# A change to a kernel

A Trainium2 kernel in Tile. Each change is traced through the code before it is run; then its result is given, and at the end why.

## The inputs

From the reference program:

~~~python
D_MODEL = 1024
BATCH = 1
SEQ = 512
DEPTH = 2
GRID_W = 64
HEAD_DIM = 64
A_HEADS = 8
A_KV_HEADS = 2
B_HEADS = 8
B_KV_HEADS = 2
C_HEADS = D_MODEL // HEAD_DIM
Q_BLOCK = 128
WINDOW = 128
NA_KH = 8
NA_KW = 16
MEM_TOKENS = 256
MEM_HEADS = 4
MEM_HEAD_DIM = D_MODEL // MEM_HEADS
D_FF = 256 * ((8 * D_MODEL // 3 + 255) // 256)
ROPE_THETA = 10000.0
LN_EPS = 1e-5
RMS_EPS = 1e-6
ALPHA = (2.0 * DEPTH) ** 0.25
BETA = (8.0 * DEPTH) ** -0.25
N_EVEN = (DEPTH + 1) // 2
N_ODD = DEPTH // 2
A_Q = A_HEADS * HEAD_DIM
A_KV = A_KV_HEADS * HEAD_DIM
B_Q = B_HEADS * HEAD_DIM
B_KV = B_KV_HEADS * HEAD_DIM
AB_IN = A_Q + 2 * A_KV + B_Q + 2 * B_KV
AB_OUT = (A_HEADS + B_HEADS) * HEAD_DIM
AB_SPLITS = [A_Q, A_Q + A_KV, A_Q + 2 * A_KV, A_Q + 2 * A_KV + B_Q, A_Q + 2 * A_KV + B_Q + B_KV]
C_WIDTH = C_HEADS * HEAD_DIM
kernel_name = "hybrid_axial_window_neighbourhood_encoder"
_drawn_inputs = setup_inputs
def setup_inputs(seed: int = 0) -> dict:
    key = jax.random.key(seed)
    ks = jax.random.split(key, 20)
    nrm = jax.random.normal
    f32 = jnp.float32
    d_sc = D_MODEL ** -0.5
    return {
        "x": nrm(ks[0], (BATCH, SEQ, D_MODEL), f32),
        "mem": nrm(ks[1], (BATCH, MEM_TOKENS, D_MODEL), f32),
        "ln_g": 1.0 + 0.02 * nrm(ks[2], (DEPTH, 4, D_MODEL), f32),
        "ln_b": 0.02 * nrm(ks[3], (DEPTH, 4, D_MODEL), f32),
        "ffn_w_gate": nrm(ks[4], (DEPTH, 2, D_MODEL, D_FF), f32) * d_sc,
        "ffn_w_up": nrm(ks[5], (DEPTH, 2, D_MODEL, D_FF), f32) * d_sc,
        "ffn_w_down": nrm(ks[6], (DEPTH, 2, D_FF, D_MODEL), f32) * (D_FF ** -0.5) * BETA,
        "ab_w_in": nrm(ks[7], (N_EVEN, D_MODEL, AB_IN), f32) * d_sc,
        "ab_w_out": nrm(ks[8], (N_EVEN, AB_OUT, D_MODEL), f32) * (AB_OUT ** -0.5) * BETA,
        "ab_q_gain": 1.0 + 0.02 * nrm(ks[9], (N_EVEN, HEAD_DIM), f32),
        "ab_k_gain": 1.0 + 0.02 * nrm(ks[10], (N_EVEN, HEAD_DIM), f32),
        "ab_sink": 0.5 * nrm(ks[11], (N_EVEN, B_HEADS), f32),
        "c_w_in": nrm(ks[12], (N_ODD, D_MODEL, 3 * C_WIDTH), f32) * d_sc,
        "c_w_out": nrm(ks[13], (N_ODD, C_WIDTH, D_MODEL), f32) * (C_WIDTH ** -0.5) * BETA,
        "c_rpb": 0.1 * nrm(ks[14], (N_ODD, C_HEADS, 2 * NA_KH - 1, 2 * NA_KW - 1), f32),
        "mem_w_q": nrm(ks[15], (DEPTH, D_MODEL, D_MODEL), f32) * d_sc,
        "mem_w_kv": nrm(ks[16], (DEPTH, D_MODEL, 2 * D_MODEL), f32) * d_sc,
        "mem_w_o": nrm(ks[17], (DEPTH, D_MODEL, D_MODEL), f32) * d_sc * BETA,
    }
def setup_inputs(seed=0):
    import zlib
    import numpy as np
    out = dict(_drawn_inputs(seed))
    spreads = {}
    factors = {'ab_q_gain': 8.0, 'ab_k_gain': 8.0, 'ab_sink': 8.0, 'c_rpb': 8.0}
    for name, (base, spread) in spreads.items():
        noise = np.random.default_rng([zlib.crc32(name.encode()), seed]).standard_normal(out[name].shape)
        drawn = base * np.exp(spread * noise) if base else spread * noise
        out[name] = __import__('jax').numpy.asarray(drawn.astype(out[name].dtype))
    for name, factor in factors.items():
        out[name] = (out[name] * factor).astype(out[name].dtype)
    return out
~~~

## The kernel

This version passes the check below. Parts that the changes do not touch are left out, as marked.

~~~python
import heapq
import math
from contextlib import ExitStack
import numpy as np
import concourse.bass as bass
import concourse.tile as tile
from concourse import mybir
from concourse._compat import with_exitstack
from concourse.masks import make_identity
F32 = mybir.dt.float32
F32R = mybir.dt.float32r
BF16 = mybir.dt.bfloat16
I32 = mybir.dt.int32
AF = mybir.ActivationFunctionType
ALU = mybir.AluOpType
AX = mybir.AxisListType
P = 128
ADDED = (2, 4)
D = 1024
S = 512
NT = S // P
KB = D // P
DFF = 2816
MEM = 256
GRID_W = 64
ROWS = S // GRID_W
ALPHA = 4.0 ** 0.25
LN_EPS = 1e-5
RMS_EPS = 1e-6
BIG = 1e30
C_BLOCKS = [(0, 24, 0), (8, 32, 1), (24, 32, 1), (40, 24, 2)]
BIAS_W = 32
BIAS_L, BIAS_R = 8, 8
class Op:
    __slots__ = ("engine", "ns", "call", "deps", "users", "wait", "ready", "end", "frees", "index", "rank", "dma")
class Space:
    def __init__(self, bufs):
        self.free = [0.0] * bufs
        self.queue = []
        self.next = 0
class Recorder:
    def __init__(self, graph, name):
        self.graph, self.name = graph, name
    def __getattr__(self, method):
        return lambda *args, **kw: self.graph.record(self.name, method, args, kw)
class Graph:
    LATENCY = {"tensor": 55.0, "vector": 36.0, "scalar": 36.0, "gpsimd": 85.0, "sync": 60.0}
    PATIENT = ("vector", "scalar")
    ENGINES = ("tensor", "vector", "scalar", "gpsimd", "sync")
    def __init__(self, tc):
        self.tc, self.nc = tc, tc.nc
        self.ops, self.spaces, self.tiles = [], {}, {}
        for e in self.ENGINES:
            setattr(self, e, Recorder(self, e))
        self.banks, self.after = None, None
    def tile(self, pool, shape, dtype, tag, name, bufs):
        space = self.spaces.setdefault(tag, Space(bufs))
        t = pool.tile(shape, dtype, tag=tag, name=name, bufs=bufs)
        key = t[:].tensor.name
        info = {"space": space, "users": set(), "log": [], "bank": pool is self.banks}
        self.tiles[key] = info
        space.queue.append(info)
        return t
    @staticmethod
    def extent(ap):
        dims = [list(d) for d in ap.ap]
        step = abs(dims[0][0]) or 1
        p0, lo = divmod(ap.offset, step)
        inner = [d for d in dims[1:] if d[1] > 1 and d[0] != 0]
        lo += sum(d[0] * (d[1] - 1) for d in inner if d[0] < 0)
        inner = sorted((abs(d[0]), d[1]) for d in inner)
        size = 1
        while inner and inner[0][0] <= size:
            size += inner[0][0] * (inner[0][1] - 1)
            inner.pop(0)
        runs = [lo]
        for stride, n in inner:
            runs = [r + stride * i for r in runs for i in range(n)]
        if len(runs) > 16:
            runs, size = [min(runs)], max(runs) + size - min(runs)
        return p0, p0 + dims[0][1], tuple((r, r + size) for r in sorted(runs))
    @staticmethod
    def cost(engine, method, out, ins, kw):
        n = 1
        for d in (out if method != "tensor_reduce" else ins[0]).ap[1:]:
            n *= d[1]
        wide = any(z.space == bass.MemoryType.PSUM for z in ins + [out]) if engine != "sync" else False
        if method == "dma_start":
            return max(n * out.ap[0][1] * 4 / 300.0, 600.0) if engine == "sync" else 600.0
        if engine == "tensor":
            return max((n + 32) / 2.4, 110)
        small = sum(1 for z in ins if z.ap[-1][1] == 1 and n > 1)
        if engine == "vector":
            if method in ("tensor_copy", "tensor_scalar") and not wide:
                n = n / 2
            return n / 0.96 + 152 + 60 * (small > 0) + 83 * ("accum_out" in kw)
        if engine == "scalar":
            return n / 1.2 + (165 if wide else 195) + 95 * small + 190 * ("accum_out" in kw)
        return n * {"tensor_scalar": 2.85, "memset": 0.9}.get(method, 2.2) + {"memset": 60}.get(method, 180)
    def record(self, engine, method, args, kw):
        kw = dict(kw)
        aps = [z for z in list(args) + list(kw.values()) if hasattr(z, "tensor")]
        outs = [kw[k] for k in ("out", "accum_out") if k in kw]
        if "out" not in kw:
            outs.insert(0, args[0])
# ... lines 106 to 113 left out
        if self.after and engine in self.after[1]:
            op.deps.add(self.after[0])
        for z, writes in [(z, False) for z in ins] + [(z, True) for z in outs]:
            info = self.tiles.get(z.tensor.name)
            if info is None:
                continue
            p0, p1, runs = self.extent(z)
            opens = writes and kw.get("start", False)
            keep = []
            for q, w, a0, a1, other in info["log"]:
# ... lines 124 to 135 left out
    def emit(self):
# ... lines 137 to 148 left out
        def release(op, t):
            op.ready = max(op.ready, t)
            op.wait -= 1
            if op.wait == 0:
                heapq.heappush(heaps[op.engine], (op.ready, op.rank, op.index, op))
        def grant(space):
            while space.next < len(space.queue) and space.free:
                info = space.queue[space.next]
                space.next += 1
                if info["users"]:
                    t = heapq.heappop(space.free)
                    for op in info["users"]:
                        release(op, t)
        def arrive(e):
            while heaps[e] and heaps[e][0][0] <= now[e]:
                _, rank, i, op = heapq.heappop(heaps[e])
                heapq.heappush(ready[e], (rank, i, op))
# ... lines 166 to 172 left out
        while done < len(self.ops):
# ... lines 174 to 199 left out
            now[e] = t + op.ns
            late = {"sync": 2600.0, "tensor": 165.0}.get(e, 5000.0 if op.dma else 0.0)
            end = now[e] + late
            done += 1
            for u in op.users:
                release(u, now[e] if e == u.engine and not op.dma else end + self.LATENCY[u.engine])
            touched = set()
            for info in op.frees:
                info["left"] -= 1
                info["at"] = max(info.get("at", 0.0), end)
                if info["left"] == 0:
                    heapq.heappush(info["space"].free, info["at"] + 60.0)
                    touched.add(info["space"])
            for space in touched:
                grant(space)
class Kernel:
    def __init__(self, ctx, tc, a, out):
        self.tc, self.a, self.out = tc, a, out
        self.nc = Graph(tc)
        pool = lambda name, bufs, **kw: ctx.enter_context(tc.tile_pool(name=name, bufs=bufs, **kw))
        self.cst = pool("cst", 1)
        self.big = pool("big", 1)
        self.t2p = pool("t2p", 1)
        self.slp = pool("slp", 1)
        self.sm = pool("sm", 8)
        self.psp = self.nc.banks = pool("psp", 8, space=bass.MemoryType.PSUM)
        self.dram = pool("dram", 1, space=bass.MemoryType.DRAM)
        self.n = 0
        self.keep = False
    def name(self, s):
        self.n += 1
        return f"{s}_{self.n}"
    BUFS = {"t2": 14, "slab": 31, "a": 3, "d": 2, "t": 3}
    def tile(self, pool, shape, dt, tag, bufs=None):
        return self.nc.tile(pool, shape, dt, tag, self.name(tag), bufs or self.BUFS.get(tag, 1))
    def t2(self, dt=F32R, shape=(P, 512)):
        return self.tile(self.t2p, list(shape), dt, "t2")
    def slab(self, dt=F32R, shape=(P, 1024)):
        return self.tile(self.slp, list(shape), dt, "slab")
    def pair(self):
        z = self.slab(F32R, (P, 2, 512))
        return z[:, 0, :], z[:, 1, :]
    def ps(self, tag):
        return self.tile(self.psp, [P, 512], F32, tag)
    def small(self, n, tag, bufs=8):
        return self.tile(self.sm, [P, n], F32, tag, bufs)
    def split(self, src, hi, lo, scale=None):
        nc = self.nc
        if scale is None:
            nc.scalar.copy(hi, src)
            nc.vector.tensor_tensor(out=lo, in0=src, in1=hi.bitcast(F32), op=ALU.subtract)
        else:
            nc.scalar.activation(hi, src, AF.Copy, scale=scale)
            nc.vector.scalar_tensor_tensor(
                out=lo, in0=src, scalar=scale, in1=hi.bitcast(F32), op0=ALU.mult, op1=ALU.subtract
            )
    def mm3(self, ps, st, mv, first, last, **kw):
        mm = self.nc.tensor.matmul
        mm(ps, st[0], mv[0], start=first, stop=False, **kw)
        mm(ps, st[0], mv[1], start=False, stop=False, **kw)
        mm(ps, st[1], mv[0], start=False, stop=last, **kw)
    def wide(self, raw, shape, added=False):
        nc = self.nc
        hi, lo = self.slab(F32R, (P, *shape)), self.slab(F32R, (P, *shape))
        nc.scalar.copy(hi, raw)
        if added:
            nc.scalar.activation(lo, raw, AF.Copy, scale=-1.0)
            nc.gpsimd.dma_start(out=lo, in_=raw, accum_op=ALU.add)
        else:
            nc.vector.tensor_tensor(out=lo, in0=raw, in1=hi.bitcast(F32), op=ALU.subtract)
        return hi, lo
    def weights(self, srcs, shape, added=False):
        raw = self.slab(F32, (P, *shape))
        for part, src in srcs:
            self.nc.sync.dma_start(out=part(raw), in_=src)
        return self.wide(raw, shape, added)
    def w_block(self, w, r0, nr, c0, nc_, added=False):
        src = w[r0 : r0 + nr * P, c0 : c0 + nc_].rearrange("(k p) f -> p k f", p=P)
        return self.weights([(lambda r: r, src)], (nr, nc_), added)
    def w_cols(self, w, c0, added=False):
        return [self.w_block(w, 512 * i, 4, c0, 256, added) for i in range(2)]
    def w_cols512(self, w, c0, added=False):
        return [self.w_block(w, 256 * i, 2, c0, 512, added) for i in range(4)]
    def w_rows(self, w, r0, c0=None, added=False):
        if c0 is not None:
            hi, lo = self.w_block(w, r0, 2, c0, 512, added)
            return [(hi[:, b], lo[:, b]) for b in range(2)]
        got = [self.w_block(w, r0 + P * b, 1, 0, D, added) for b in range(2)]
        return [(hi[:, 0], lo[:, 0]) for hi, lo in got]
    def w_rows_pairs(self, w, r0, c0=None, added=False):
        def block(b, n, cols):
            srcs = []
            for s in range(2):
                r = r0 + 256 * s + 64 * b
                srcs.append(
                    (lambda z, s=s: z[64 * s : 64 * s + 64], w[r : r + 64 * n, cols].rearrange("(b p) f -> p b f", p=64))
                )
            return self.weights(srcs, (n, cols.stop - cols.start), added)
        if c0 is None:
            return [(hi[:, 0], lo[:, 0]) for hi, lo in (block(b, 1, slice(0, D)) for b in range(2))]
        return block(0, 2, slice(c0, c0 + 512))
    def rsqrt(self, sums, n, tag, mean, eps):
        nc = self.nc
        y = self.small(n, tag + "y")
        nc.vector.tensor_scalar(y, sums, mean, eps, ALU.mult, ALU.add)
        nc.gpsimd.tensor_tensor(out=y, in0=y, in1=self.nhalf[:, :n], op=ALU.pow)
        return y
    def to_features(self, t):
# ... lines 308 to 310 left out
        for q in range(2):
# ... lines 312 to 317 left out
            if self.keep:
                if t % 2 == 0:
                    self.quarters[q, t // 2] = self.slab(F32, (P, 4, 256))
                nc.scalar.copy(self.quarters[q, t // 2][:, :, (t % 2) * P : (t % 2) * P + P], ps.rearrange("p (k n) -> p k n", k=4))
    def mix(self, dst, x, y, op, engine="vector"):
        getattr(self.nc, engine).tensor_tensor(out=dst, in0=x, in1=y, op=op)
        return dst
    def mixed_features(self):
        b, quarter = self.quarters, lambda: self.slab(F32, (P, 4, 256))
        t1 = self.mix(quarter(), b[0, 1], b[0, 0], ALU.subtract)
        t2 = self.mix(quarter(), b[1, 1], t1, ALU.subtract)
        part = lambda k, n: [z[:, 4 * k : 4 * k + 4, 256 * n : 256 * n + 256] for z in (self.xh, self.xl)]
        self.right = {1: part(0, 0), 2: part(1, 0), 3: part(1, 1)}
        self.right[6] = self.wide(t2, (4, 256))
        self.right[5] = self.wide(t1, (4, 256))
        t3 = self.mix(b[0, 1], b[1, 1], b[0, 1], ALU.subtract)
        self.right[7] = self.wide(t3, (4, 256))
        t4 = self.mix(b[1, 0], b[1, 0], t2, ALU.subtract)
        self.right[4] = part(0, 1)
        self.split(t4, *self.right[4])
    def xT(self, k, lo, hi):
        return self.xh[:, k, lo:hi], self.xl[:, k, lo:hi]
    def load_ln(self, i):
        got = []
        for name in ("ln_g", "ln_b"):
            z = self.slab(F32)
            self.nc.gpsimd.dma_start(out=z, in_=self.a[name][i : i + 1, :].broadcast_to([P, D]))
            got.append(z)
        return got
    def layer_norm(self, t, st, gb):
        nc = self.nc
        g, b = gb
        x = self.x[t]
        nmu = self.small(1, "nmu")
        nc.vector.tensor_scalar(nmu, st[:, 0:1], st[:, 1:2], -1.0 / D, ALU.add, ALU.mult)
        var = self.small(1, "var")
        nc.scalar.activation(self.junk, x, AF.Square, bias=nmu, scale=1.0, accum_out=var)
        y = self.slab(F32)
        nc.vector.scalar_tensor_tensor(out=y, in0=x, scalar=nmu, in1=g, op0=ALU.add, op1=ALU.mult)
        r = self.rsqrt(var, 1, "ln", 1.0 / D, LN_EPS / ALPHA**2)
        nc.vector.scalar_tensor_tensor(out=x, in0=y, scalar=r, in1=b, op0=ALU.mult, op1=ALU.add)
    def down_bank(self, acts, wts, t, h, coef, tag="d"):
        ps = self.ps(tag)
        for i, (act, w) in enumerate(zip(acts, wts)):
            self.mm3(ps, [z[:, t * P : (t + 1) * P] for z in act], w, i == 0, i == len(acts) - 1)
        v = self.x[t][:, h * 512 : (h + 1) * 512]
        self.nc.vector.scalar_tensor_tensor(out=v, in0=ps, scalar=coef, in1=v, op0=ALU.mult, op1=ALU.add)
    def down(self, acts, wts, coef, ln=None):
        nc = self.nc
        n = len(acts)
        for t in range(NT):
            st = self.small(2, "st") if ln else None
            for h in range(2):
                ps = self.ps("d")
                for i in range(n):
                    a = [z[:, t * P : (t + 1) * P] for z in acts[i]]
                    w = [z[:, h * 512 : (h + 1) * 512] for z in wts[i]]
                    self.mm3(ps, a, w, i == 0, i == n - 1)
                v = self.x[t][:, h * 512 : (h + 1) * 512]
                acc = {"accum_out": st[:, h : h + 1]} if ln else {}
                nc.vector.scalar_tensor_tensor(out=v, in0=ps, scalar=coef, in1=v, op0=ALU.mult, op1=ALU.add, **acc)
            if ln:
                self.layer_norm(t, st, ln["gb"])
                self.keep = ln["keep"]
                if ln["last"]:
                    dst = self.out.rearrange("(r c) d -> c r d", c=GRID_W)[16 * t : 16 * t + 16]
                    nc.sync.dma_start(out=dst, in_=self.x[t])
                else:
                    self.to_features(t)
    def project(self, w, b, ps, lo, hi):
        for k in range(KB):
            st = [z[:, k % 4, b * P : (b + 1) * P] for z in w[k // 4]]
            self.mm3(ps[:, lo:hi], st, self.xT(k, lo, hi), k == 0, k == KB - 1)
    def gated(self, pg, pu, n=512, dst=None):
        nc = self.nc
        sg = self.t2(F32)
        nc.scalar.activation(sg[:, :n], pg, AF.Silu)
        if dst is None:
            nc.vector.tensor_tensor(out=sg[:, :n], in0=pu, in1=sg[:, :n], op=ALU.mult)
        else:
            halves = lambda z: z[:, :n].rearrange("p (s n) -> p s n", s=2)
            nc.vector.tensor_tensor(out=dst, in0=halves(pu), in1=halves(sg), op=ALU.mult)
        return sg
# ... lines 401 to 429 left out
    def hidden(self, wg, wu, c0, dst):
        nc = self.nc
        w = {}
        for name, z, r in (("11", wg, 0), ("21", wu, 0), ("22", wu, 512), ("12", wg, 512)):
            w[name] = self.slab(F32, (P, 4, 256))
            nc.sync.dma_start(out=w[name], in_=z[r : r + 512, c0 : c0 + 256].rearrange("(k p) f -> p k f", p=P))
        shape, new = (4, 256), lambda: self.slab(F32, (P, 4, 256))
        left = {1: self.wide(w["11"], shape, 1 in ADDED)}
        s1 = self.mix(new(), w["21"], w["22"], ALU.add)
        left[2] = self.wide(w["12"], shape, 2 in ADDED)
        s2 = self.mix(new(), s1, w["11"], ALU.subtract)
        left[6] = self.wide(s2, shape, 6 in ADDED)
        left[5] = self.wide(s1, shape, 5 in ADDED)
        s3 = self.mix(w["21"], w["11"], w["21"], ALU.subtract)
        left[7] = self.wide(s3, shape, 7 in ADDED)
        s4 = self.mix(s2, w["12"], s2, ALU.subtract)
        left[3] = self.wide(s4, shape, 3 in ADDED)
        left[4] = self.wide(w["22"], shape, 4 in ADDED)
        def product(m, ps, first):
            for b in range(2):
                for k in range(4):
                    st = [z[:, k, b * P : (b + 1) * P] for z in left[m]]
                    mv = [z[:, k, :] for z in self.right[m]]
                    self.mm3(ps[:, b * 256 : b * 256 + 256], st, mv, first and b == k == 0, k == 3, skip_group_check=True)
        pa, pb, pc = self.ps("a"), self.ps("a"), self.ps("a")
        v, u, y = (self.t2(F32) for _ in range(3))
        flat = lambda z: z.rearrange("p b n -> p (b n)")
        product(1, pa, True)
# ... lines 458 to 474 left out
    def split_pair(self, z):
        hi, lo = self.pair()
        if len(z.shape) == 3:
            self.split(z, *(y.rearrange("p (s n) -> p s n", s=z.shape[1]) for y in (hi, lo)))
        else:
            self.split(z, hi, lo)
        return hi, lo
    def down_fast(self, h1, h2, w, r1, r2, coef, u2):
# ... lines 483 to 486 left out
        def mix(dst, x, y, op):
            nc.vector.tensor_tensor(out=dst, in0=x, in1=y, op=op)
            return dst
        bs = {}
        for name, r, c in (("11", r1, 0), ("12", r1, 512), ("22", r2, 512), ("21", r2, 0)):
            z = self.slab(F32, (P, 2, 512))
            nc.sync.dma_start(out=z, in_=w[r : r + 256, c : c + 512].rearrange("(b p) f -> p b f", p=P))
            bs[name] = z
        wide = lambda z: self.wide(z, (2, 512))
        left, right = {}, {}
        left[1] = self.split_pair(a11)
        right[1] = wide(bs["11"])
        t1 = mix(self.slab(F32, (P, 2, 512)), bs["12"], bs["11"], ALU.subtract)
        t2 = mix(self.slab(F32, (P, 2, 512)), bs["22"], t1, ALU.subtract)
        t3 = mix(bs["12"], bs["22"], bs["12"], ALU.subtract)
        s1 = mix(self.t2(F32), a21, a22, ALU.add)
        s2 = mix(self.t2(F32), s1, a11, ALU.subtract)
        left[6], right[6] = self.split_pair(s2), wide(t2)
        hh, hl = wide(h2.rearrange("p s b n -> p s (b n)"))
        left[2], left[4] = (hh[:, 0], hl[:, 0]), (hh[:, 1], hl[:, 1])
        right[2] = wide(bs["21"])
        t4 = mix(bs["21"], bs["21"], t2, ALU.subtract)
        left[5], right[5] = self.split_pair(s1), wide(t1)
        s3 = mix(self.t2(F32), a11, a21, ALU.subtract)
        left[7], right[7] = self.split_pair(s3), wide(t3)
        s4 = mix(self.t2(F32), a12, s2, ALU.subtract)
        left[3], right[3] = self.split_pair(s4), wide(bs["22"])
        right[4] = wide(t4)
# ... lines 515 to 517 left out
        if first:
            u2 = self.slab(F32, (P, 2, 512))
        into = {
            1: lambda b: u2[:, b], 6: lambda b: u2[:, b], 2: lambda b: x[b][:, n1], 5: lambda b: x[2 + b][:, n2],
# ... lines 522 to 524 left out
        for m, tag in ((1, "d"), (6, "t"), (2, 1), (5, "t"), (7, "d"), (3, 5), (4, 7)):
            for b in range(2):
# ... lines 527 to 533 left out
                if m == 1 and first:
                    nc.scalar.activation(v, ps, AF.Copy, scale=coef)
                else:
                    nc.vector.scalar_tensor_tensor(out=v, in0=ps, scalar=coef, in1=v, op0=ALU.mult, op1=ALU.add)
        return u2
    def ffn(self, i, ln_i, last, aside=None):
        nc = self.nc
        wg, wu, wd = (self.a[n][i] for n in ("ffn_w_gate", "ffn_w_up", "ffn_w_down"))
        coef, u2 = 0.5 / ALPHA, None
        for g in range(4):
            h1, h2 = (self.slab(F32, (P, 2, 2, 256)) for _ in range(2))
            if g == 0:
                self.ffn_by_tokens(wg, wu, i == 0, h1)
                self.mixed_features()
            else:
                self.hidden(wg, wu, 256 * g, h1)
            self.hidden(wg, wu, 1024 + 256 * g, h2)
            u2 = self.down_fast(h1, h2, wd, 256 * g, 1024 + 256 * g, coef, u2)
            if g == 0 and aside:
                nc.after = [op for op in nc.ops if op.dma][-1], {"sync"}
                aside()
                nc.after = None
        for t, h in ((0, 1), (2, 0), (2, 1), (1, 1), (3, 0), (3, 1)):
            v = self.x[t][:, h * 512 : (h + 1) * 512]
            nc.gpsimd.tensor_tensor(out=v, in0=v, in1=u2[:, t % 2], op=ALU.add)
        acts, ws = [], []
        for g in range(8, 11):
            both = self.hidden(wg, wu, 256 * g, self.slab(F32, (P, 2, 2, 256)))
            acts += [self.split_pair(both[:, :, b]) for b in range(2)]
            if g == 9:
                continue
            rows = [8] if g == 8 else [9, 10]
            gb = self.load_ln(ln_i) if g == 10 else None
            ws = [z for r in rows for z in self.w_rows(wd, 256 * r)]
            self.down(acts, ws, coef, {"gb": gb, "last": last, "keep": i == 1} if g == 10 else None)
            acts = []
    def transposed(self, parts):
        ps = self.ps("t")
        for lo, n, src in parts:
            self.nc.tensor.transpose(ps[:, lo : lo + n], src, self.ident[:n, :n])
        return ps
    def split_t2(self, ps, lo=0, hi=512, scale=None):
        h, l = self.pair()
        self.split(ps[:, lo:hi], h[:, lo:hi], l[:, lo:hi], scale)
        return h, l
    def normalise(self, u, r, on_vector):
        if on_vector and u.shape[1] > 256:
            return self.nc.vector.tensor_scalar(u, u, r, None, ALU.mult)
        engine = self.nc.vector if on_vector else self.nc.gpsimd
        engine.tensor_tensor(out=u, in0=u, in1=r.broadcast_to(list(u.shape)), op=ALU.mult)
    def softmax(self, u, rows, mn, lo, n, sums=None, on_vector=False):
        nc = self.nc
        l = self.small(1, "l")
        nc.scalar.activation(u[:rows, :n], sums if sums is not None else u[:rows, :n], AF.Exp, bias=mn[:rows], scale=-1.0, accum_out=l[:rows])
        nc.vector.reciprocal(l[:rows], l[:rows])
        self.normalise(u[:rows, lo:n], l[:rows], on_vector)
    def rope(self, src, n_heads, tab, t, dst):
# ... lines 591 to 593 left out
        c = cs[:, 0:1, :].broadcast_to([P, n_heads, 64])
        tmp = self.t2(F32)
        sv = src.rearrange("p (h d) -> p h d", d=64)
        tv = tmp[:, :w].rearrange("p (h d) -> p h d", d=64)
        for half in range(2):
# ... lines 599 to 601 left out
            )
        m = self.t2(F32)
        mv = m[:, :w].rearrange("p (h d) -> p h d", d=64)
        nc.vector.tensor_tensor(out=mv, in0=sv, in1=c, op=ALU.mult)
# ... lines 606 to 608 left out
    def rms(self, ps, n_heads):
        nc = self.nc
        w = n_heads * 64
        sq = self.t2(F32)
        nc.scalar.activation(sq[:, :w], ps, AF.Square)
        sums = self.small(8, "rh")[:, :n_heads]
        nc.vector.tensor_reduce(out=sums, in_=sq[:, :w].rearrange("p (h d) -> p h d", d=64), axis=AX.X, op=ALU.add)
        r = self.rsqrt(sums, n_heads, f"rms{n_heads}", 1.0 / 64, RMS_EPS)
# ... lines 617 to 623 left out
    def padded(self):
        tiles = [self.slab(F32R, (P, NT, 2, P)) for _ in range(2)]
        for z in tiles:
            self.nc.gpsimd.memset(z.bitcast(F32), 0.0)
        return tiles
    def mixer_ab(self, ln_i, last):
        nc, a = self.nc, self.a
        w_in, w_out = a["ab_w_in"], a["ab_w_out"]
        room = []
        def halves():
            if not room:
                z = self.slab(F32, (P, 2, 512))
                room.extend([z[:, 0, :], z[:, 1, :]])
            return room.pop(0)
        nc.after = [op for op in nc.ops if op.engine == "sync"][-1], {"sync"}
        tabs = {}
        for name, gain in (("q", "ab_q_gain"), ("k", "ab_k_gain"), ("b", None)):
            tab = halves()
            tab = tab.rearrange("p (t d) -> p t d", t=NT)
            src = a["rope_1d"] if gain is None else a["rope_2d"]
            for t in range(NT):
                nc.sync.dma_start(out=tab[:, t, :], in_=src.rearrange("(r c) d -> c r d", c=GRID_W)[16 * t : 16 * t + 16])
            if gain:
                gn = self.small(128, "gain", 1)
                nc.sync.dma_start(out=gn[:, 0:64], in_=a[gain][0:1, :].broadcast_to([P, 64]))
                for h in range(2):
                    nc.sync.dma_start(
                        out=gn[:, 64 + 32 * h : 96 + 32 * h],
                        in_=a[gain][0:1, 32 - 32 * h : 64 - 32 * h].broadcast_to([P, 32]),
                    )
                for t in range(NT):
                    nc.gpsimd.tensor_tensor(out=tab[:, t, :], in0=tab[:, t, :], in1=gn, op=ALU.mult)
            tabs[name] = tab
        nsink = self.small(8, "nsink", 1)
        nc.sync.dma_start(out=nsink, in_=a["ab_sink"][0:1, :].broadcast_to([P, 8]))
        nc.vector.tensor_scalar(nsink, nsink, -1.0, None, ALU.mult)
        nc.after = None
        def proj(ps, t, w, ks=range(KB)):
            for k in ks:
                st = self.xT(k, t * P, (t + 1) * P)
                mv = [z[:, k % 2, :] for z in w[k // 2]]
                self.mm3(ps, st, mv, k == 0, k == KB - 1)
            return ps
        def pairs(z, s=None):
            v = z.rearrange("p (pr s d) -> p s pr d", s=2, d=64)
            return v if s is None else v[:, s]
        def value(src, vp, t, n=1):
            dst = []
            for z in vp:
                v = z[:, t].rearrange("p v c -> p (v c)")
                dst.append(bass.AP(v.tensor, v.offset, [list(v.ap[0]), [256, n], [192, 2], [1, 64]]))
            self.split(src.rearrange("p (t v c) -> p t v c", t=n, v=2), *dst)
        def by_rows(z, natural):
            return z.rearrange("p (c r) -> p r c", r=ROWS) if natural else z
        def queries(tiles, pr, natural):
            ps = self.transposed([(t * P, P, tiles[t][:, pr * P : (pr + 1) * P]) for t in range(NT)])
            both = self.pair()
            for s, z in enumerate(both):
                own, other = slice(64 * s, 64 * s + 64), slice(64 - 64 * s, 128 - 64 * s)
                shape = lambda y: y.rearrange("p (r c) -> p r c", r=ROWS) if natural else y
                src = by_rows(ps[own], natural)
                nc.scalar.activation(shape(z[own]), src, AF.Copy, scale=-0.125)
                nc.vector.scalar_tensor_tensor(
                    out=shape(z[other]), in0=src, scalar=-0.125, in1=shape(z[own].bitcast(F32)), op0=ALU.mult, op1=ALU.subtract
                )
            return both
        def keys(tile_, natural):
            got = []
            for s in range(2):
                ps = self.transposed([(t * P, P, tile_[:, t, s].rearrange("p c d -> p (c d)")) for t in range(NT)])
                both = self.pair()
                shape = lambda y: y.rearrange("p (r c) -> p r c", r=ROWS) if natural else y
                self.split(by_rows(ps, natural), *(shape(z) for z in both))
                got.append(both)
            return got
        w0, w1 = self.w_cols512(w_in, 0), self.w_cols512(w_in, 512)
        qa, qb, va = [halves() for _ in range(NT)], [halves() for _ in range(NT)], self.padded()
        ka, kb = (self.slab(F32, (P, NT, 2, 2, 64)) for _ in range(2))
        for cg, t in ((0, 0), (0, 1), (0, 2), (1, 0), (0, 3), (1, 1), (1, 2), (1, 3)):
            ps = proj(self.ps("a"), t, w1 if cg else w0)
# ... lines 704 to 710 left out
        def scores(q, k, t, lo, n):
            ps = self.ps("a")
            for i in range(2):
                nc.tensor.matmul(ps[:, :n], q[:, t * P : (t + 1) * P], k[i][:, lo : lo + n], start=i == 0, stop=i == 1)
            return ps
        def weights_a(pr, s):
            if s == 0:
                q[0] = queries(qa, pr, False)
            p = {}
            for t in range(NT):
                ps = scores(q[0][s], kA[s], t, 0, S)
                mn = self.small(1, "mn")
                nc.vector.tensor_reduce(out=mn, in_=ps, axis=AX.X, op=ALU.min)
                u = self.t2(F32)
                self.softmax(u, P, mn, 0, S, sums=ps, on_vector=t == 0)
                for kk in range(NT):
                    p[t, kk] = u[:, kk * P : (kk + 1) * P]
            return p
        def weights_b(pr, s):
            if s == 0:
                q[0] = queries(qb, pr, True)
            p = {}
            for t in range(NT):
                b0, b1 = max(t - 1, 0), min(t + 2, NT)
                n = (b1 - b0) * P
                ps = scores(q[0][s], kB[s], t, b0 * P, n)
                u = self.t2(F32)
                head = nsink[:, s * 4 + pr : s * 4 + pr + 1]
                nc.gpsimd.tensor_copy(u[:, 0:1], head)
                mn = self.small(1, "mn")
                m0 = (b0 - t + 1) * P
                nc.vector.tensor_tensor_reduce(
                    out=u[:, 1 : 1 + n], in0=ps[:, :n], in1=self.band[:, m0 : m0 + n], scale=1.0, scalar=head,
                    op0=ALU.add, op1=ALU.min, accum_out=mn,
                )
                self.softmax(u, P, mn, 1, 1 + n)
                for kk in range(b0, b1):
                    p[t, kk] = u[:, 1 + (kk - b0) * P : 1 + (kk - b0 + 1) * P]
            return p
        def turned(p):
            got = []
            for kk in range(NT):
                ts = [t for t in range(NT) if (t, kk) in p]
                pt = self.transposed([(t * P, P, p[t, kk]) for t in ts])
                lo, hi = ts[0] * P, (ts[-1] + 1) * P
                got.append((lo, hi, [z[:, lo:hi] for z in self.split_t2(pt, lo, hi)]))
            return got
        def attend(po, s, pts, vp):
            for kk, (lo, hi, pt) in enumerate(pts):
                v = [z[:, kk, s, :] for z in vp]
                self.mm3(po[:, lo:hi], v, pt, s == 0 and kk == 0, s == 1 and kk == NT - 1, skip_group_check=True)
        w2 = self.w_cols512(w_in, 1024)
        vt, vt_, qb_ = self.t2(F32), [], {}
        def last_columns(t, half):
            if half == 0:
                qb_[t] = self.ps("d")
            ps = proj(qb_[t], t, w2, range(4 * half, 4 * half + 4))
            if half == 1:
                self.rope(ps[:, 0:256], 4, tabs["b"], t, pairs(qb[t], 1))
                self.rope(ps[:, 256:384], 2, tabs["b"], t, kb[:, t])
                nc.scalar.copy(vt[:, t * P : (t + 1) * P], ps[:, 384:512])
        def values_turned():
            ps = self.transposed([(t * P, P, vt[:, t * P : (t + 1) * P]) for t in range(NT)])
            vt_.append(self.t2(F32))
            nc.scalar.copy(vt_[0].rearrange("p (r c) -> p r c", r=ROWS), by_rows(ps, True))
        def values_b():
            value(self.transposed([(t * P, P, vt_[0][:, t * P : (t + 1) * P]) for t in range(NT)]), vb, 0, NT)
        def share(h, t):
            self.down_bank(acts[:4], [[z[:, b] for z in wa[h][b0]] for b0 in range(2) for b in range(2)], t, h, 1.0 / ALPHA)
        def half_rows(h):
            wa[h] = [self.w_rows_pairs(w_out, 128 * b, 512 * h) for b in range(2)]
# ... lines 782 to 797 left out
        for n, (f, v, pr, s) in enumerate(heads):
# ... lines 799 to 804 left out
            if s == 1:
                if n < 8:
                    acts.append(self.split_t2(po))
                else:
# ... lines 809 to 812 left out
                    acts.append((h, l))
            for g in aside.get(n, []):
                g()
        gb = self.load_ln(ln_i)
        ws = [z for b in range(2) for z in self.w_rows_pairs(w_out, 512 + 128 * b)]
        self.down(acts[4:], ws, 1.0 / ALPHA, {"gb": gb, "last": last, "keep": False})
    def bias_tables(self):
        g = self.a["rpb_g"]
        row = ROWS * (BIAS_L + BIAS_R + 31)
        self.bias = []
        for head in range(16):
            z = self.tile(self.dram, [P, BIAS_W * ROWS], F32, f"bias{head}")
            src = bass.AP(g.tensor, g.offset + head * ROWS * row + 15 * ROWS, [[row, ROWS], [-ROWS, 16], [1, BIAS_W * ROWS]])
            self.nc.sync.dma_start(out=z.rearrange("(c r) f -> r c f", r=ROWS), in_=src)
            self.bias.append(z)
    def mixer_c(self, ln_i, last):
        nc, a = self.nc, self.a
        w_in, w_out = a["c_w_in"], a["c_w_out"]
        ends = [self.slab(F32R, (P, KB, P)) for _ in range(2)]
        def values(grp, t):
            if t == 0:
                wv[0] = self.w_cols(w_in, 2 * D + 256 * grp)
                vp[grp] = [self.slab(F32R, (P, 2, 4, 2, 64)) for _ in range(2)]
                if grp == 0:
                    for dst, lo in ((slice(64, 128), 0), (slice(0, 64), 448)):
# ... lines 838 to 846 left out
        def queries(pair, first=False):
# ... lines 848 to 850 left out
            for lo, hi in [(0, 128), (128, 256), (256, 512)] if first else [(0, 512)]:
                self.project(wq[0], pair % 2, ps, lo, hi)
            parts = self.t2(), self.t2()
            self.split(ps, *parts, scale=-0.125)
            qs[pair] = self.pair()
            for s, z in enumerate(qs[pair]):
                for i, part in enumerate(parts):
                    nc.sync.dma_start(
                        out=z[64 * i : 64 * i + 64].bitcast(F32), in_=part[64 * s : 64 * s + 64].bitcast(F32)
                    )
        def keys(pair, first=False):
# ... lines 862 to 864 left out
            for lo, hi in [(0, 256), (256, 512)] if first else [(0, 512)]:
                self.project(wk[0], pair % 2, ps, lo, hi)
            parts = self.t2(), self.t2()
            self.split(ps, *parts)
            ks[pair] = [self.pair() for _ in range(2)]
            for s, both in enumerate(ks[pair]):
                for z, part in zip(both, parts):
                    for i in range(2):
                        nc.sync.dma_start(
                        out=z[64 * i : 64 * i + 64].bitcast(F32), in_=part[64 * s : 64 * s + 64].bitcast(F32)
                    )
        def biases(pair):
            table, inner = self.t2(F32), self.t2(F32)
            got = []
            for s in range(2):
                tab = table[:, s * 256 : s * 256 + 256]
                nc.gpsimd.dma_start(out=tab, in_=self.bias[2 * pair + s])
                outer = self.t2(F32)
                dst = [outer[:, 0:192], inner[:, s * 256 : s * 256 + 256], outer[:, 192:384]]
                for i, off in enumerate((64, 0, 0)):
# ... lines 885 to 893 left out
        def weights_of(pair):
            got = []
            for q, k, table in zip(qs.pop(pair), ks.pop(pair), biases(pair)):
                both = [self.t2(F32), self.t2(F32)]
                nc.gpsimd.memset(both[0][:, 0:64], 0.0)
                nc.gpsimd.memset(both[1][:, 448:512], 0.0)
                l = self.small(4, "l4")
                us = []
                for t, (kc, w, kind) in enumerate(C_BLOCKS):
# ... lines 903 to 921 left out
        def turned(us):
            pts = []
            for u in us:
                part = lambda t, j: u[t][:, j * P : (j + 1) * P]
                banks = [
                    [part(0, 1), part(1, 0), part(1, 1), part(2, 0)],
                    [part(2, 1), part(3, 0), part(0, 0), part(3, 1)],
                ]
                got = [self.split_t2(self.transposed([(i * P, P, z) for i, z in enumerate(bank)])) for bank in banks]
                pts.append(got)
            return pts
        def attend(pts, pair):
            pos = [self.ps("d") for _ in range(2)]
            for s, po in enumerate(pos):
                for j in range(4):
                    dst = po[:, j * P : j * P + 256] if j < 3 else po.rearrange("p (c n) -> p c n", c=4)[:, 0:4:3]
                    v = vp[pair // 2][j // 2][:, j % 2, 2 * (pair % 2) + s].rearrange("p z c -> p (z c)")
                    for i, z in enumerate(pts[s][j // 2]):
# ... lines 940 to 943 left out
                        )
            o = self.t2(F32)
            for s, po in enumerate(pos):
                y = o[64 * s : 64 * s + 64]
# ... lines 948 to 950 left out
        def share(n):
            h, t = divmod(n, 4)
            if t == 0:
                wo[h] = [z for r in range(2) for z in self.w_rows(w_out, 256 * r, 512 * h)]
            self.down_bank(acts[:4], wo[h], t, h, 1.0 / ALPHA, "a")
# ... lines 956 to 986 left out
    def memory_turned(self):
        raw = [self.slab(F32) for _ in range(2)]
        for m, z in enumerate(raw):
            self.nc.sync.dma_start(out=z, in_=self.a["mem"][m * P : (m + 1) * P])
        self.mt = []
        for kk in range(4):
            ps = self.transposed(
                [(j * 256 + m * P, P, raw[m][:, (2 * kk + j) * P : (2 * kk + j + 1) * P]) for j in range(2) for m in range(2)]
            )
            self.mt.append(self.split_t2(ps))
    def memory(self, i, ln_i, last):
# ... lines 998 to 1000 left out
        memT = lambda k, lo, hi: [z[:, (k % 2) * 256 + lo : (k % 2) * 256 + hi] for z in mt[k // 2]]
        def project(head):
            wk, wv = self.w_cols(w_kv, 256 * head), self.w_cols(w_kv, D + 256 * head)
            ps = self.ps("a")
            for b in range(2):
# ... lines 1006 to 1016 left out
            v = self.split_t2(ps)
            wq = self.w_cols(w_q, 256 * head)
            q = []
            for b in range(2):
                ps = self.ps("a")
                for lo, hi in [(0, 256), (256, 512)] if head == 0 else [(0, 512)]:
                    self.project(wq, b, ps, lo, hi)
                q.append(self.split_t2(ps, scale=-1.0 / 16))
            return kt, v, q
        def weights_of(kt, q):
            p = []
            for tt in range(2):
                ps = self.ps("a")
                for j in range(2):
                    t = 2 * tt + j
                    for b in range(2):
# ... lines 1033 to 1038 left out
                        )
                mn = self.small(2, "mn2")
                nc.vector.tensor_reduce(out=mn, in_=ps.rearrange("p (j m) -> p j m", j=2), axis=AX.X, op=ALU.min)
                u = self.t2(F32)
                for j in range(2):
                    c = slice(j * 256, j * 256 + 256)
# ... lines 1045 to 1050 left out
                pt = self.transposed(
                    [(t * P, P, p[t // 2][:, (t % 2) * 256 + kb * P : (t % 2) * 256 + (kb + 1) * P]) for t in range(NT)]
                )
                pts.append(self.split_t2(pt))
            got = []
            for db in range(2):
                po = self.ps("d")
                for kb in range(2):
                    c = kb * 256 + db * P
                    self.mm3(po, [z[:, c : c + P] for z in v], pts[kb], kb == 0, kb == 1)
                got.append(self.split_t2(po))
            return got
        acts = []
        kt, v, q = project(0)
        for head in range(4):
            p, now = weights_of(kt, q), v
            if head < 3:
                kt, v, q = project(head + 1)
            else:
                self.down(acts[:4], self.w_rows(w_o, 0) + self.w_rows(w_o, 256), 1.0 / ALPHA)
            acts += attend(p, now)
        gb = self.load_ln(ln_i)
        self.down(acts[4:], self.w_rows(w_o, 512) + self.w_rows(w_o, 768), 1.0 / ALPHA, {"gb": gb, "last": last, "keep": True})
    def load_x(self, t):
        src = self.a["x"].rearrange("(r c) d -> c r d", c=GRID_W)[16 * t : 16 * t + 16]
        self.nc.sync.dma_start(out=self.x[t], in_=src)
    def masks(self):
        self.band = self.tile(self.cst, [P, 384], F32, "band")
        self.nc.sync.dma_start(out=self.band, in_=self.a["band"])
        self.near = self.tile(self.cst, [P, 3, 32], F32, "near")
        self.nc.sync.dma_start(out=self.near, in_=self.a["near"])
    def run(self, phases=8):
        nc, a = self.nc, self.a
        self.ident = self.tile(self.cst, [P, P], F32, "ident")
        make_identity(self.tc.nc, self.ident)
        self.xh = self.tile(self.big, [P, KB, S], F32R, "xh")
        self.xl = self.tile(self.big, [P, KB, S], F32R, "xl")
        self.x = []
        for t in range(NT):
            self.x.append(self.tile(self.big, [P, D], F32, f"x{t}"))
        self.nhalf = self.tile(self.cst, [P, 8], F32, "nhalf")
        nc.gpsimd.memset(self.nhalf, -0.5)
        self.junk = self.tile(self.cst, [P, D], BF16, "junk")
        steps = [
            lambda last: self.ffn(0, 0, last, self.masks),
            lambda last: self.mixer_ab(1, last),
            lambda last: self.memory(0, 2, last),
            lambda last: self.ffn(1, 3, last, self.bias_tables),
            lambda last: self.ffn(2, 4, last),
            lambda last: self.mixer_c(5, last),
            lambda last: self.memory(1, 6, last),
            lambda last: self.ffn(3, 7, last),
        ]
        for i in range(phases):
            steps[i](i == phases - 1)
        nc.emit()
@with_exitstack
def tile_encoder(ctx: ExitStack, tc: tile.TileContext, a: dict, out: bass.AP, phases=8):
    Kernel(ctx, tc, a, out).run(phases)
def _rope(pos, dim):
    inv = np.float32(10000.0) ** (-np.arange(0, dim, 2, dtype=np.float32) / np.float32(dim))
    return pos[:, None] * inv[None, :]
def _table(ang):
    c, s = np.cos(ang.astype(np.float64)), np.sin(ang.astype(np.float64))
    return np.concatenate([c, c, -s, s], axis=1).astype(np.float32)
def _constants():
    n = np.arange(S)
    row, col = (n // GRID_W).astype(np.float32), (n % GRID_W).astype(np.float32)
    two = np.concatenate([_rope(row, 32), _rope(col, 32)], axis=1)
    q, k = np.arange(P)[:, None], np.arange(384)[None, :] - P
    band = np.where(np.abs(k - q) <= 128, 0.0, BIG).astype(np.float32)
    near = np.full((P, 3, 32), BIG, np.float32)
    for i, (qc, kc) in enumerate([(0, 0), (16, 8), (48, 40)]):
# ... lines 1124 to 1126 left out
        near[:, i, :] = np.where((key >= start[:, None]) & (key < start[:, None] + 16), 0.0, BIG)
    return {"rope_2d": _table(two), "rope_1d": _table(_rope(n.astype(np.float32), 64)), "band": band, "near": near}
def _layout(inputs):
    v = {k: np.ascontiguousarray(np.asarray(z)) for k, z in inputs.items()}
# ... lines 1131 to 1153 left out
def kernel(**inputs):
    import concourse.bacc as bacc
    from concourse.bass_utils import run_bass_kernel_spmd
    arrays = _layout(inputs)
    nc = bacc.Bacc("TRN2", target_bir_lowering=False, num_devices=1)
    a = {k: nc.dram_tensor(k, v.shape, mybir.dt.from_np(v.dtype), kind="ExternalInput").ap() for k, v in arrays.items()}
    out = nc.dram_tensor("out", (S, D), F32, kind="ExternalOutput").ap()
    with tile.TileContext(nc) as tc:
        tile_encoder(tc, a, out)
    r = run_bass_kernel_spmd(nc, [arrays], core_ids=[0])
    return r.results[0]["out"].reshape(1, S, D)
~~~

## The check

Each version is built for the chip and then run in the instruction-level simulator with its race detector on. The run must end, and the outputs must be finite and agree with the reference within bounds. A version can fail by a data race, a semaphore race, a deadlock, NaN or inf, wrong values, a read of memory that it has not written, or a refusal by the build. The simulator fills memory that was never written with NaN and refuses most reads of bytes that still belong to an earlier tile. Tile gives a tile its slot at its first write; tiles of one tag take their slots in the order in which the code first writes them, while other ready work may be reordered; a deadlock over slots is found when the kernel is built. The race detector takes semaphore waits and drains, with what follows from them, as order. Queue order serves between TensorE's matmuls and transposes, except in the row-tile case below; on another engine it does not order a compute instruction's write after an earlier compute instruction's read, whatever the distance. It also counts as data races, when nothing orders them, two engines on one PSUM bank and 32-partition quadrant, reads included; two matmuls from different row tiles of one tiling mode into one bank and quadrant; and two Pool instructions in which different Q7 cores both read or both write the same 16 partitions, the cores being counted from each operand's start partition. A wait on an engine's compute instruction covers its earlier compute instructions. Most reads of SBUF or PSUM bytes last written under another tensor's name are refused, padding included.

## Change 1, to the kernel above

~~~diff
--- before.py
+++ after.py
@@ -55,7 +55,7 @@
         self.banks, self.after = None, None
     def tile(self, pool, shape, dtype, tag, name, bufs):
         space = self.spaces.setdefault(tag, Space(bufs))
-        t = pool.tile(shape, dtype, tag=tag, name=name, bufs=bufs)
+        t = pool.tile(shape, dtype, tag=tag, name=name, bufs=min(bufs,{'t2':14,'slab':31,'a':3,'d':2,'t':3}.get(tag,bufs)))
         key = t[:].tensor.name
         info = {"space": space, "users": set(), "log": [], "bank": pool is self.banks}
         self.tiles[key] = info
@@ -229,7 +229,7 @@
     def name(self, s):
         self.n += 1
         return f"{s}_{self.n}"
-    BUFS = {"t2": 14, "slab": 31, "a": 3, "d": 2, "t": 3}
+    BUFS = {"t2": 24, "slab": 50, "a": 3, "d": 2, "t": 3}
     def tile(self, pool, shape, dt, tag, bufs=None):
         return self.nc.tile(pool, shape, dt, tag, self.name(tag), bufs or self.BUFS.get(tag, 1))
     def t2(self, dt=F32R, shape=(P, 512)):
~~~

### Trace

1. The diff, hunk by hunk.
- Hunk 1, `Graph.tile`: the `bufs` passed to `pool.tile` is capped at t2 14, slab 31, a 3, d 2, t 3; other tags keep their value. `Space(bufs)` on the line above still receives the uncapped value.
- Hunk 2, `BUFS`: t2 goes from 14 to 24 and slab from 31 to 50; the PSUM tags a, d and t are unchanged. No operand, shape, index or instruction is added or removed.

2. Does memory grow? `min(24,14)` = 14 and `min(50,31)` = 31. A t2 tile is 512 × 4 = 2 KiB per partition and a slab is 1024 × 4 = 4 KiB, so the pools stay at 28 KiB and 124 KiB. PSUM stays at 3 + 2 + 3 = 8 banks. For `small` tags, `.get(tag,bufs)` returns `bufs`, so `min` leaves 8 or 1. The real allocation equals the earlier one.

3. What changes, then? `self.nc` is the `Graph`, and `Recorder` only stores calls: `self.graph.record(self.name, method, args, kw)`. The real instructions are produced in `nc.emit()`, which simulates a list schedule with `heaps`, `ready` and `now[e]`. The lines that pop an op and call it are left out (174 to 199), as are parts of `record`. The printed part shows that slot availability gates which ops can be popped, and so it shapes the order in which Tile sees the code.

4. The gate. `self.free = [0.0] * bufs`; `grant` runs `while space.next < len(space.queue) and space.free`, pops one free entry per tile and calls `release` on its users. An entry returns only at `if info["left"] == 0`, after the tile's last user has been scheduled.
- Before: slabs 1 to 31 are granted at once, and slab 32 only after some earlier slab's last user is scheduled. At any point of the emitted order, at most 31 slabs are open.
- After: slabs 1 to 50 are granted at once, and up to 50 slabs and 24 t2 tiles may be open in the emitted order, against 31 and 14 real slots.

5. Does the schedule use the extra room? Weight loads such as `nc.sync.dma_start(out=w[name], in_=z[...])` in `hidden` read a DRAM input that is absent from `self.tiles`, and they write a fresh slab. Apart from `self.after`, only the grant holds them. A load costs max(1024 × 128 × 4 / 300, 600), about 1750 ns. `hidden` takes 4 raw + 2 mixes + 14 wide = 20 slabs; `down_fast` takes 4 + 2 + 16 wide + 5 pairs = 27, plus `u2` on the first trip. From g = 1, one trip is 2 + 20 + 20 + 27 = 69 slabs. Its seven products of 24 matmuls per `hidden`, each at least 110 ns, come later than the loads and splits. The sync, scalar and vector ops therefore run ahead up to the grant limit, now 50.

6. Can a 32nd live slab overwrite a live one? Tile gives the slot at the first write and waits for a release that depends on all accessors of the earlier tile, and it generates the semaphores for read-after-write and write-after-read from the emitted accesses. The overflow appears as waiting, not as a race or a stale read.

7. Can that waiting end? Tile first-writes tiles of one tag in emitted order, which is now the run-ahead order. Take `hidden` followed by `down_fast`. The loads of `bs["11"]`, `"12"`, `"22"`, `"21"` and of the next `hidden` have no data dependency, so they are emitted before writes like `left[3]` and `left[4]`, which wait on DMAs and mixes. They take real slots first. Each is released only after further slabs are written: raw needs `hi` and `lo` in `wide`, and `bs["12"]` needs `t1`, `t2` and `wide(t3)`. Slabs also stay held for long: `self.right[5]`, `[6]`, `[7]` are 6 slabs read by every `hidden`, `u2` lives across g = 0 to 3, and `h1`, `h2` live until `down_fast`. That leaves 22 slots for a window the model believes is 41 wide. Once 31 are held and none can be released before a later first write, the wait forms a cycle.

8. Can reordering break the cycle? Matmuls whose operands are complete can run once their turn in the emitted TensorE order comes, and release wide pairs, which resolves some overflows. They need PSUM tiles, however, and a, d and t are also taken in emitted order; their evacuations write t2 tiles, which are overcommitted 24 to 14. `mixer_ab` and `mixer_c` add the same pressure with held `qa`, `qb`, `padded` and `pair()` slabs. One stuck point across eight phases is enough.

9. Numerics. The emitted order still obeys `op.deps` from the access log, which is untouched, so accumulation order inside a bank and all values would likely be preserved if the build completed.

10. Weighing. Space, operands and values close in steps 2, 6 and 9. The guarantee in step 4, that emitted order never holds more tiles than slots exist, is removed, and steps 5 and 7 show run-ahead loads spending that margin. A pass needs every overflow to drain by reordering, which is possible but not likely. The forecast is a deadlock over slab or t2 slots, found when the kernel is built.

Verdict before the run: it deadlocks (chance of passing: 20 in 100).

### Result

The version deadlocked.

~~~text
DeadlockException: Deadlock detected!
Tile slab_157_235 (needed by I-4552, InstDMACopy from kernel.py::112) is waiting for a slot of tag 'slab' of pool 'slp' (bufs=31); all of that tag's slots are held by slab_100_178, slab_103_181, slab_104_182, slab_105_183, slab_107_185, slab_108_186, slab_109_187, slab_111_189, slab_112_190, slab_113_191, slab_114_192, slab_116_194, slab_129_207, slab_130_208, slab_131_209, slab_132_210, slab_133_211, slab_136_214, slab_137_215, slab_147_225, slab_148_226, slab_155_233, slab_156_234, slab_53_131, slab_54_132, slab_55_133, slab_56_134, slab_57_135, slab_58_136, slab_88_166, slab_99_177.
Tile t_122_200 (needed by I-4576, InstMatmult from kernel.py::112) is waiting for a slot of tag 't' of pool 'psp' (bufs=3); all of that tag's slots are held by t_119_197, t_120_198, t_121_199.
If the tiles on a line above must be live at the same time, raise bufs= for their tag or give some of them another tag.
  line 1161, in kernel: with tile.TileContext(nc) as tc:
~~~

## Trying a fix

Step 7 found it: `slab_157_235` waits with all 31 slabs held, and `t_122_200` with all 3 `t` banks held, after `Space(bufs)` granted 50. This repair bounds granted tiles by real slots, while 24 and 50 may still set grant times; `grant` is where both meet.

~~~diff
--- before.py
+++ after.py
@@ -56,5 +56,7 @@
     def tile(self, pool, shape, dtype, tag, name, bufs):
         space = self.spaces.setdefault(tag, Space(bufs))
-        t = pool.tile(shape, dtype, tag=tag, name=name, bufs=min(bufs,{'t2':14,'slab':31,'a':3,'d':2,'t':3}.get(tag,bufs)))
+        real = min(bufs, {"t2": 14, "slab": 31, "a": 3, "d": 2, "t": 3}.get(tag, bufs))
+        space.spare = bufs - real
+        t = pool.tile(shape, dtype, tag=tag, name=name, bufs=real)
         key = t[:].tensor.name
         info = {"space": space, "users": set(), "log": [], "bank": pool is self.banks}
@@ -153,5 +155,5 @@
                 heapq.heappush(heaps[op.engine], (op.ready, op.rank, op.index, op))
         def grant(space):
-            while space.next < len(space.queue) and space.free:
+            while space.next < len(space.queue) and len(space.free) > space.spare:
                 info = space.queue[space.next]
                 space.next += 1
~~~

`free` holds 50 entries less the open slabs, and 24 less the open t2 tiles. Stopping at `spare`, 19 and 10, keeps at most 31 and 14 open in the emitted order, as before the change. The heap still hands out the wider plan's earlier times. Memory is unchanged. The remaining risk is the new order itself: it could expose a race, or a left-out line may read `space.free`. The restored bound outweighs both. Chance of passing: 83 in 100.

The patched version passed the check.

The run confirms that bounding granted tiles by real slots ends the deadlock; the patched version was not run on a chip. The patch cures the fault. It gives up the part of the change that let 50 slabs and 24 t2 tiles be open, and keeps only the wider model's grant times. The pool for `t` was never overcommitted: it has 3 banks in both counts, so the limit of 50 reaches `t_122_200` only indirectly. That the emitted order keeps to the bound also rests on left-out lines of `emit`, which pop and call the ops.

## Why change 1 failed

The rule is the check's own: Tile gives a tile its slot at its first write, and tiles of one tag are first written in the order in which the code writes them. Before the change `Space(bufs)` and `pool.tile` took the same number, so `grant` never opened more tiles of a tag than the pool had slots, and the order that `emit` produced always fitted.

On a chip. The build stops while the instructions are being ordered, so no program exists and nothing reaches a chip.

The trace in hindsight. Steps 4 and 7 decided it: the limit in the model rose above the real slots, and the run-ahead loads are the likely way into the cycle. The message names a DMA copy that waits for a slab, but it does not print what keeps each holder from its release. One detail is false: step 7 lists `t2` among the slabs that `bs["12"]` needs before its release, but `t2` reads `bs["22"]` and `t1`; `bs["12"]` waits for `t1`, `t3` and `wide(t3)`. Step 8 is too broad where it says that PSUM evacuations write t2 tiles: in `down_fast` the printed `into` entries send them to the slab `u2` and to `x`, and `split_t2` writes a slab pair. The counts hold: 20 slabs in `hidden`, 27 in `down_fast`, 69 per trip, 22 against 41. The first result settles step 8's doubt: the overflow did not drain. Its t2 route and its remarks on `mixer_ab` and `mixer_c` stay unconfirmed: the patched version bounds both tags at once, so its pass does not show that t2 alone would have deadlocked. Steps 3, 5 and 8 leaned on left-out parts of `emit`, `record` and `hidden`.

To carry over. When a kernel orders its instructions with its own slot model before handing them to Tile, check in any change of buffer counts that the model never opens more tiles of a tag than the `bufs` given to `pool.tile`. If it can open more, the build may still succeed where the extra waits drain, so count the long-lived tiles and dependency-free loads that would fill the real slots.
